# Earlier prefetch of stage 3's second weight block, with the scalar and vector engine orders around stages 2 and 3 rearranged to match

A Trainium2 kernel in raw Bass, reviewed for correctness before it was run.

## The reference

~~~python
import jax, jax.numpy as jnp
from jax import lax
import numpy as np
D_MODEL = 1024
BATCH = 1
SEQ = 512
DEPTH = 1
D_CONV = D_MODEL
CONV_WIDTH = 3
HEAD_DIM = 64
N_HEADS = D_MODEL // HEAD_DIM
N_KV_HEADS = N_HEADS // 8
GROUP = N_HEADS // N_KV_HEADS
WINDOW = 128
BLOCK = 128
N_BUCKETS = 32
MAX_DISTANCE = 128
D_FF = 4 * D_MODEL
EPS = 1e-6
NEG_INF = -1e30
Q_COLS = N_HEADS * HEAD_DIM
KV_COLS = N_KV_HEADS * HEAD_DIM
IN_COLS = 3 * D_CONV + Q_COLS + 2 * KV_COLS + 2 * D_MODEL
SPLITS = (D_CONV, 2 * D_CONV, 3 * D_CONV,
          3 * D_CONV + Q_COLS,
          3 * D_CONV + Q_COLS + KV_COLS,
          3 * D_CONV + Q_COLS + 2 * KV_COLS,
          3 * D_CONV + Q_COLS + 2 * KV_COLS + D_MODEL)
kernel_name = "hybrid_conv_swa_gated_block"
def rmsnorm(x, g):
    xf = x.astype(jnp.float32)
    y = xf * lax.rsqrt(jnp.mean(xf * xf, axis=-1, keepdims=True) + EPS)
    return (y * g.astype(jnp.float32)).astype(x.dtype)
def t5_causal_bucket(dist):
    n = np.maximum(dist, 0)
    max_exact = N_BUCKETS // 2
    ratio = np.log(np.maximum(n, max_exact).astype(np.float32) / max_exact) / np.log(MAX_DISTANCE / max_exact)
    large = max_exact + (ratio * (N_BUCKETS - max_exact)).astype(np.int32)
    large = np.minimum(large, N_BUCKETS - 1)
    return np.where(n < max_exact, n, large).astype(np.int32)
def short_conv(u, w):
    c = u.shape[-1]
    return lax.conv_general_dilated(
        u, w[:, None, :].astype(u.dtype), window_strides=(1,),
        padding=[(CONV_WIDTH - 1, 0)],
        dimension_numbers=("NWC", "WIO", "NWC"),
        feature_group_count=c)
def sliding_window_attention(q, k, v, sinks, rel_bias):
    b, t = q.shape[0], q.shape[1]
    nb = t // BLOCK
    qb = q.reshape(b, nb, BLOCK, N_KV_HEADS, GROUP, HEAD_DIM)
    pad = ((0, 0), (BLOCK, 0), (0, 0), (0, 0))
    kp = jnp.pad(k, pad).reshape(b, nb + 1, BLOCK, N_KV_HEADS, HEAD_DIM)
    vp = jnp.pad(v, pad).reshape(b, nb + 1, BLOCK, N_KV_HEADS, HEAD_DIM)
    kb = jnp.concatenate([kp[:, :-1], kp[:, 1:]], axis=2)
    vb = jnp.concatenate([vp[:, :-1], vp[:, 1:]], axis=2)
    s = jnp.einsum("bnqkgd,bnskd->bnkgqs", qb, kb).astype(jnp.float32) * (HEAD_DIM ** -0.5)
    qi = np.arange(BLOCK)[:, None]
    kj = np.arange(2 * BLOCK)[None, :]
    dist = qi + BLOCK - kj
    in_window = (dist >= 0) & (dist < WINDOW)
    bias = rel_bias.astype(jnp.float32)[t5_causal_bucket(dist)]
    bias = jnp.transpose(bias, (2, 0, 1)).reshape(N_KV_HEADS, GROUP, BLOCK, 2 * BLOCK)
    key_pos = np.arange(nb)[:, None] * BLOCK + kj - BLOCK
    mask = in_window[None] & (key_pos >= 0)[:, None, :]
    s = jnp.where(mask[:, None, None], s + bias, NEG_INF)
    sink = jnp.broadcast_to(sinks.astype(jnp.float32).reshape(N_KV_HEADS, GROUP, 1, 1),
                            s.shape[:-1] + (1,))
    p = jax.nn.softmax(jnp.concatenate([s, sink], axis=-1), axis=-1)[..., :-1]
    o = jnp.einsum("bnkgqs,bnskd->bnqkgd", p.astype(vb.dtype), vb)
    return o.reshape(b, t, N_HEADS * HEAD_DIM)
def setup_inputs(seed: int = 0) -> dict:
    key = jax.random.key(seed)
    ks = jax.random.split(key, 14)
    f32 = jnp.float32
    nrm = lambda k, shape, scale: jax.random.normal(k, shape, f32) * scale
    return {
        "x": nrm(ks[0], (BATCH, SEQ, D_MODEL), 1.0),
        "attn_norm_g": 1.0 + nrm(ks[1], (DEPTH, D_MODEL), 0.05),
        "w_in": nrm(ks[2], (DEPTH, D_MODEL, IN_COLS), D_MODEL ** -0.5),
        "conv_w": nrm(ks[3], (DEPTH, CONV_WIDTH, D_CONV), CONV_WIDTH ** -0.5),
        "w_conv_out": nrm(ks[4], (DEPTH, D_CONV, D_MODEL), D_CONV ** -0.5),
        "attn_sinks": nrm(ks[5], (DEPTH, N_HEADS), 0.5),
        "rel_bias": nrm(ks[6], (N_BUCKETS, N_HEADS), 0.5),
        "w_attn_out": nrm(ks[7], (DEPTH, Q_COLS, D_MODEL), Q_COLS ** -0.5),
        "w_o": nrm(ks[8], (DEPTH, D_MODEL, D_MODEL), D_MODEL ** -0.5),
        "mlp_norm_g": 1.0 + nrm(ks[9], (DEPTH, D_MODEL), 0.05),
        "w_up": nrm(ks[10], (DEPTH, D_MODEL, D_FF), D_MODEL ** -0.5),
        "w_down": nrm(ks[11], (DEPTH, D_FF, D_MODEL), D_FF ** -0.5),
        "final_norm_g": 1.0 + nrm(ks[12], (D_MODEL,), 0.05),
    }
def reference(x, attn_norm_g, w_in, conv_w, w_conv_out, attn_sinks, rel_bias, w_attn_out, w_o,
              mlp_norm_g, w_up, w_down, final_norm_g):
    b, t, _ = x.shape
    for l in range(DEPTH):
        h = rmsnorm(x, attn_norm_g[l])
        proj = h @ w_in[l]
        u_b, u_c, u_x, q, k, v, g_conv, g_attn = jnp.split(proj, SPLITS, axis=-1)
        y_conv = (u_b * short_conv(u_c * u_x, conv_w[l])) @ w_conv_out[l]
        attn = sliding_window_attention(
            q.reshape(b, t, N_HEADS, HEAD_DIM),
            k.reshape(b, t, N_KV_HEADS, HEAD_DIM),
            v.reshape(b, t, N_KV_HEADS, HEAD_DIM),
            attn_sinks[l], rel_bias)
        y_attn = attn @ w_attn_out[l]
        mixed = jax.nn.sigmoid(g_conv) * y_conv + jax.nn.sigmoid(g_attn) * y_attn
        x = x + mixed @ w_o[l]
        h2 = rmsnorm(x, mlp_norm_g[l])
        x = x + jnp.square(jax.nn.relu(h2 @ w_up[l])) @ w_down[l]
    return rmsnorm(x, final_norm_g)
_drawn_inputs = setup_inputs
def setup_inputs(seed=0):
    import zlib
    import numpy as np
    out = dict(_drawn_inputs(seed))
    spreads = {}
    factors = {'attn_sinks': 8.0}
    for name, (base, spread) in spreads.items():
        noise = np.random.default_rng([zlib.crc32(name.encode()), seed]).standard_normal(out[name].shape)
        drawn = base * np.exp(spread * noise) if base else spread * noise
        out[name] = __import__('jax').numpy.asarray(drawn.astype(out[name].dtype))
    for name, factor in factors.items():
        out[name] = (out[name] * factor).astype(out[name].dtype)
    return out
~~~

## The kernel before

This version passed the check below.

Parts that the change does not touch are left out, as marked.

~~~python
from contextlib import ExitStack
import numpy as np
import concourse.bass as bass
from concourse import mybir
F32 = mybir.dt.float32
F32R = mybir.dt.float32r
ALU = mybir.AluOpType
ACT = mybir.ActivationFunctionType
P = 128
D = 1024
T = 512
KT = D // P
TB = T // P
HEADS, KV, HD = 16, 2, 64
QUADS = 4
WINDOW, BUCKETS, MAX_DIST = 128, 32, 128
FF = 4 * D
EPS, NEG = 1e-6, -1e30
SCALE = HD ** -0.5
COL_B, COL_C, COL_X, COL_Q = 0, D, 2 * D, 3 * D
COL_KV = 4 * D
COL_GC = COL_KV + 2 * KV * HD
COL_GA = COL_GC + D
SC = 256
S_KV, S_Q = 0, 1
S_MIX = S_Q + 4
S_OUT = S_MIX + 3 * 4
STAGES = 12
M1, N2, M6, M5, M7, M3, N4 = range(7)
MOVING = ("B11", "B21", "T2", "T1", "T3", "B22", "T4")
# ... lines 31 to 54 left out
KINDS = (["kv"] + ["q"] * 4 + ["c", "x", "b"] * 4 + ["gc"] * 4)
FREES = {"kv": "AD", "q": "AD", "c": "AA", "x": "DD", "b": "DD", "gc": "AA"}
# ... lines 57 to 62 left out
PARTED = [0, 1] + list(range(3, STAGES, 2))
def part_no(s, i):
    return 7 * PARTED.index(s) + i
def alone(s):
# ... lines 67 to 71 left out
def slot_of(s, i):
    return part_no(s, i) % 3
def home_of(s, name):
    if name == "T4":
# ... lines 76 to 98 left out
def build(nc, x, attn_norm_g, w_in, conv_w, w_conv_out, attn_sinks, rel_bias, w_attn_out, w_o,
          mlp_norm_g, w_up, w_down, final_norm_g, out):
    ctx = ExitStack()
    with ctx:
# ... lines 103 to 146 left out
        rbc = place("rbc", [P, TB, P], offset=ty_at + 4 * T)
        zc11, zc12, zc22 = (place(n, [P, 4, 2 * P], offset=o) for n, o in
                            (("zc11", ta_at), ("zc12", tz_at), ("zc22", ty_at)))
        b2_sum, b1_sum = (place(n, [P, 4, 2 * P], offset=two_at + 6 * KT * T + o) for n, o in
                          (("b2_sum", 0), ("b1_sum", KT * T)))
        m2_sum, m1_sum = (place(n, [P, 4, 2 * P], offset=o) for n, o in (("m2_sum", ta_at), ("m1_sum", tz_at)))
        gfin = place("gfin", [P, D], offset=ty_at)
        BUF = 4 * 2048
# ... lines 155 to 196 left out
        bias_rows = nc.dram_tensor("bias_rows", (HEADS, 3 * P), F32)
        h_sums = nc.dram_tensor("h_sums", (4, 2, P, 8 * P), F32)
        pair = [ctx.enter_context(nc.psum_tensor(f"pair{i}", [P, 2, T], F32)) for i in range(4)]
# ... lines 200 to 203 left out
        B_SC, B_PT, B_PV, B_VT = 2, 4, 6, 7
        def sem(name):
            return ctx.enter_context(nc.semaphore(name))
# ... lines 207 to 239 left out
        copied, summed, relu_done = sem("copied"), sem("summed"), sem("relu_done")
        squared, s_sum, s_hi, s_lo = sem("squared"), sem("s_sum"), sem("s_hi"), sem("s_lo")
        prod, drained, gfin_in = sem("prod"), sem("drained"), sem("gfin_in")
        passed = sem("passed")
# ... lines 244 to 272 left out
        HS = (M7, M6, M5, M3)
# ... lines 274 to 282 left out
            return {M1: a_part(s, 0, 0), N2: a_part(s, 0, 1), M6: sum_of(s, 2), M5: sum_of(s, 1),
                    M7: a_part(s, 1, 0), M3: a_part(s, 0, 1), N4: a_part(s, 1, 1)}[i]
        def gate_part(i):
            if i in (M6, M5, M3):
                return {M6: (g_hi, g_lo), M5: (s_hi_tile[2], s_lo_tile[2]), M3: (s_hi_tile[0], s_lo_tile[0])}[i]
            a, b = {M1: (0, 0), N2: (0, 1), M7: (1, 0), N4: (1, 1)}[i]
            return [four_of(h[:, part, :, :], a, b) for part in range(2)]
        def four(r):
            return pair[r][:, :, :].rearrange("p a (b n) -> p (a b) n", b=2)
        def early(b):
            return 0 if b < 2 else 1
        block = ctx.enter_context(nc.Block())
        @block.sync
        def _(sp):
            def load_chunk(c, step, it, src):
                its = [it] if isinstance(it, int) else range(it.first, it.end)
                backs = [raw_back(c + step * i) for i in its]
                n = raw_slot(c + step * first_of(it))
                assert all(raw_slot(c + step * i) == n for i in its)
                if backs[0] is not None:
                    wait_apart(sp, lo_ready, at(lambda v: v - min(backs) + 1, c, step, it))
                dst = raw[n][:, :].rearrange("p (k n) -> p k n", k=src.shape[1])
                sp.dma_start(dst, src).then_inc(raw_in[n], 16)
            def load_t(s, step, it, w, col):
                v = w.rearrange("(k p) n -> p k n", p=P)
                for a in range(2):
                    load_chunk(2 * s + a, 2 * step, it, v[:, 4 * a:4 * a + 4, cols(col, SC)])
            for b in range(TB):
                sp.dma_start(xn[:, b, :], x[b * P:(b + 1) * P, :]).then_inc(x_in[b], 16)
            load_t(S_KV, 0, 0, w_in, COL_KV)
            load_t(S_Q, 0, 0, w_in, COL_Q)
            for i in range(1, 3):
                load_t(S_Q + i, 0, 0, w_in, COL_Q + SC * i)
            sp.wait_ge(ext_step, 1 + BUCKETS)
            sp.dma_start(bias_rows[:, :], ext[:, :]).then_inc(bias_out, 16)
            sp.wait_ge(bias_out, 16)
            sp.wait_ge(xt_ready, TB)
            band = bass.AP(bias_rows, 0, [[1, P], [3 * P, HEADS], [1, 2 * P]])
            sp.dma_start(bias[:, :, :], band).then_inc(bias_in, 16)
            load_t(S_Q + 3, 0, 0, w_in, COL_Q + SC * 3)
            with sp.Fori(0, 4) as n:
                it = Pass(n, 0, 4)
                load_t(S_MIX, 3, it, w_in, n * SC + COL_C)
                load_t(S_MIX + 1, 3, it, w_in, n * SC + COL_X)
                load_t(S_MIX + 2, 3, it, w_in, n * SC + COL_B)
            def load_block(s, kh, nh):
                name = f"B{kh + 1}{nh + 1}"
                done = {"B11": b11_in, "B22": b22_in, "B12": b12_in, "B21": b21_in}[name]
                sp.dma_start(home_rows(home_of(s, name)), weights(s, kh, nh)).then_inc(done, 16)
            def load_conv_gate(n):
                load_t(S_OUT + n, 0, 0, w_in, n * SC + COL_GC)
            def load_sum(k):
                for part, t in enumerate(gate_part(HS[k])):
                    sp.dma_start(f32(t[:, :, :]), h_sums[k, part, :, :].rearrange("p (k n) -> p k n", k=4)
                                 ).then_inc(hs_in[k], 16)
            def load_residual(i):
                sp.dma_start(res[:, 2 * i:2 * i + 2, :], x[2 * P * i:2 * P * i + 2 * P, :].rearrange(
                    "(b p) n -> p b n", p=P)).then_inc(res_in[i], 16)
            def load_blocks(s):
                wait_used(sp, s - 1, M1)
                load_block(s, 0, 0)
                wait_used(sp, s - 1, N2)
                load_block(s, 0, 1)
                wait_used(sp, s - 1, M5)
                load_block(s, 1, 0)
                wait_used(sp, s - 1, M3)
                load_block(s, 1, 1)
            load_conv_gate(0)
            load_conv_gate(1)
            wait_strip(sp, S_OUT - 1)
            load_block(0, 0, 1)
            load_block(0, 0, 0)
            load_conv_gate(2)
            wait_strip(sp, S_OUT)
            load_block(0, 1, 0)
            load_conv_gate(3)
            wait_strip(sp, S_OUT + 3)
            load_block(0, 1, 1)
            sp.wait_ge(hs_out, 16 * 8)
            load_sum(0)
            load_sum(1)
            load_blocks(1)
            load_blocks(2)
            load_sum(2)
            load_sum(3)
            wait_used(sp, 2, M1)
            load_block(3, 0, 0)
            wait_used(sp, 2, N2)
            load_block(3, 0, 1)
            load_block(3, 1, 0)
            wait_used(sp, 2, M5)
            load_residual(0)
            wait_used(sp, 2, M7)
            load_residual(1)
            wait_used(sp, 2, M3)
            load_block(3, 1, 1)
            for s in range(4, STAGES):
                load_blocks(s)
            sp.wait_ge(squared, 4 * ((STAGES - 4) // 2 - 1) + 2)
            sp.dma_start(gfin[:, :], bass.AP(final_norm_g.tensor, 0, [[0, P], [1, D]])).then_inc(gfin_in, 16)
            def store(eng, b, ch):
                eng.dma_start(out[b * P:(b + 1) * P, 512 * ch:512 * ch + 512],
                              res[:, b, 512 * ch:512 * ch + 512]).then_inc(out_done, 16)
            for b, late in ((0, 1), (0, 0), (1, 1), (1, 0), (2, 1), (2, 0), (3, 1)):
                if late:
                    sp.wait_ge(out_late, b + 1)
                    store(sp, b, 1 - early(b))
                else:
                    sp.wait_ge(out_early[b], 1)
                    store(sp, b, early(b))
            sp.wait_ge(out_done, 16 * 2 * TB)
        @block.gpsimd
        def _(pool):
            g = nc.gpsimd
            g.memset(ident[:, :], 0.0).then_inc(ident_step, 1)
            g.memset(eps[:, :], EPS).then_inc(ident_step, 1)
            pool.wait_ge(ident_step, 2)
            g.affine_select(out=ident[:, :], in_=ident[:, :], compare_op=ALU.not_equal, fill=1.0, base=0,
                            pattern=[[-1, P]], channel_multiplier=1).then_inc(ident_step, 1)
            pool.wait_ge(x_in[TB - 1], 16)
            with nc.allow_non_contiguous_dma("a table of 32 x 16"):
                pool.dma_start(rbt[:, :], rel_bias.rearrange("b h -> h b")).then_inc(table_in, 16)
            pool.dma_start(sink[:, :], bass.AP(attn_sinks.tensor, 0, [[0, P], [1, HEADS]])).then_inc(table_in, 16)
            g.memset(ext[:, :], NEG).then_inc(ext_step, 1)
            pool.wait_ge(table_in, 16 * 2)
            pool.wait_ge(ext_step, 1)
            bucket = t5_bucket(np.arange(WINDOW))
            for b in range(BUCKETS):
                dist = np.flatnonzero(bucket == b)
                m0, n = 2 * P - 1 - int(dist[-1]), len(dist)
                g.tensor_copy(ext[:, m0:m0 + n], rbt[:, b:b + 1].to_broadcast([HEADS, n])).then_inc(ext_step, 1)
            for t in (pr[:, :, :, 0:P], f32(vs[:, 0, :, :, :]), tz[:, :, 0:2]):
                g.memset(t, 0.0).then_inc(zeroed, 1)
            for k in range(4):
                pool.wait_ge(hs_ready, k + 1)
                for part, t in enumerate((hs_hi[k], hs_lo[k])):
                    pool.dma_start(h_sums[k, part, :, :], f32(t[:, :, :]).rearrange("p k n -> p (k n)")
                                   ).then_inc(hs_out, 16)
            for s in range(STAGES):
                pool.wait_ge(b12_in, 16 * (s + 1))
                pool.dma_start(home_rows(home_of(s, "T3")), weights(s, 1, 1), accum_op=ALU.add).then_inc(t3_in, 16)
                if s == 0:
                    wait_strip(pool, S_OUT)
                elif s == 3:
                    pool.wait_ge(mix_f, 3)
                else:
                    wait_used(pool, s - 1, M7)
                pool.dma_start(home_rows(home_of(s, "T1")), weights(s, 0, 0)).then_inc(t1_base, 16)
                pool.wait_ge(t1_base, 16 * (s + 1))
                pool.dma_start(home_rows(home_of(s, "T1")), weights(s, 0, 1), accum_op=ALU.add).then_inc(t1_in, 16)
            def gain(b):
                pool.wait_ge(ss3_ready, b + 1)
                ch = early(b)
                r = res[:, b, 512 * ch:512 * ch + 512]
                g.tensor_tensor(r, r, gfin[:, 512 * ch:512 * ch + 512], ALU.mult).then_inc(gained, 1)
            pool.wait_ge(gfin_in, 16)
            gain(0)
            gain(1)
        N_ZEROED = 3
        @block.tensor
        def _(pe):
            mm = nc.tensor.matmul
            def transposed_strip(s, step, it, t, tstep, rhs, hooks={}, k_wait=None,
                                 bank_wait=None, by_chunk=False, swapped=False):
                first = first_of(it)
                w = wgt[weight_slot(s + step * first)][:, :, :].rearrange("p c (k n) -> p c k n", k=KT)
                quarters = [(j, e) for j in range(2) for e in range(2)]
                if by_chunk:
                    quarters = [(j, e) for e, j in quarters]
                for q, (j, e) in enumerate(quarters):
                    if e == 0 and t + tstep * first > 0:
                        who = FREES[KINDS[t - 1 + tstep * first]][j]
                        wait(pe, (free_act if who == "A" else free_dve)[j],
                             at(lambda v: frees(who, j, v), t - 1, tstep, it))
# ... lines 457 to 582 left out
            def up_product(s, i, fresh, between=None):
# ... lines 584 to 591 left out
                for kind in range(3):
                    if kind == 0:
                        pe.wait_ge(m_hi, n + 1)
                        if s < 2:
                            pe.wait_ge(s_hi, part_no(s, i) + 1)
                        elif s == 2 and i in HS:
                            pe.wait_ge(hs_in[HS.index(i)], 32)
                        elif s == 4:
                            pe.wait_ge(h2_split, i + 1)
                    elif kind == 1:
                        if s < 2:
                            pe.wait_ge(s_lo, part_no(s, i) + 1)
                        elif s == 4:
                            pe.wait_ge(h2_ready, i + 1)
# ... lines 606 to 617 left out
            def product(s, i, fresh, between=None):
# ... lines 619 to 624 left out
                for at_, (b, kind) in enumerate(order):
                    if b == 0:
                        if kind == 0:
                            pe.wait_ge(m_hi, n + 1)
                            pe.wait_ge(s_hi, part_no(s, i) + 1)
                        elif kind == 1:
                            pe.wait_ge(s_lo, part_no(s, i) + 1)
                        else:
                            pe.wait_ge(m_lo, n + 1)
# ... lines 634 to 738 left out
        def _(act):
# ... lines 740 to 851 left out
            def conv_gate_of(n, j):
                act.wait_ge(half_ready[j], S_OUT + n + 1)
                a(gco[:, 2 * n + j, :], bank[j][:, :], ACT.Sigmoid).then_inc(free_act[j], 1)
            def attn_gate_of(at_):
                if at_ < 3:
                    act.wait_ge(summed, 7 + at_)
                    z = (zc11, zc22, zc12)[at_]
                    a(z[:, :, :], z[:, :, :], ACT.Sigmoid).then_inc(sga, 1)
                else:
# ... lines 861 to 877 left out
            def s_high(s, i):
                at_ = part_no(s, i)
                if i in (M1, N2, N4):
                    if s == 0:
                        for j in range(2):
                            act.wait_ge(free_dve[j], frees("D", j, S_OUT - 1))
                    elif s == 1:
                        act.wait_ge(pv_out, QUADS * TB)
                    elif s == 3:
                        act.wait_ge(mix_f, {M1: 1, N4: 2, N2: 3}[i])
                    else:
                        act.wait_ge(squared, 4 * ((s - 5) // 2) + {M1: 1, N4: 2, N2: 3}[i])
                else:
                    act.wait_ge(s_sum, 4 * PARTED.index(s) + {M7: 1, M6: 2, M5: 3, M3: 4}[i])
                if at_ < 3:
                    act.wait_ge(pv_out, QUADS * TB)
                elif s == 3 and i in (M1, N2):
                    wait_used(act, 2, M5 if i == M1 else M3)
                else:
                    wait_used(act, PARTED[(at_ - 3) // 7], (at_ - 3) % 7)
                a(s_hi_tile[slot_of(s, i)][:, :, :], part_source(s, i)[:, :, :], ACT.Copy).then_inc(s_hi, 1)
            def copy_out(s, dst, i, scale=1.0):
                act.wait_ge(prod, 14 * s + 2 * i + 2)
                if s == 0:
                    act.wait_ge(conv1, 6 * TB)
                    for j in range(2):
                        act.wait_ge(free_dve[j], frees("D", j, S_OUT - 1))
                elif s < 3:
                    act.wait_ge(summed, 3 * (s - 1) + {M1: 1, M5: 2, M6: 3}[i])
                elif i in (M1, M6):
                    act.wait_ge(s_lo, part_no(s - 1, {M1: M6, M6: M5}[i]) + 1)
                a(dst[:, :, :], four(region(s, i))[:, :, :], ACT.Copy, scale=scale).then_inc(copied, 1)
            probs_hi(3, 2)
            hi_chunks(S_OUT + 1)
            act.wait_ge(logits, QUADS * TB)
            conv_gate_of(0, 0)
            lo_share(3, 2)
            probs_hi(3, 3)
            conv_gate_of(0, 1)
            lo_share(3, 3)
            hi_chunks(S_OUT + 2)
            s_high(0, M1)
            conv_gate_of(1, 0)
            conv_gate_of(1, 1)
            hi_chunks(S_OUT + 3)
            conv_gate_of(2, 0)
            conv_gate_of(2, 1)
            high_part(0, M1)
            s_high(0, N2)
            s_high(0, M6)
            conv_gate_of(3, 0)
            high_part(0, N2)
            conv_gate_of(3, 1)
            high_part(0, M6)
            copy_out(0, zc11, M1)
            s_high(0, M5)
            high_part(0, M5)
            s_high(0, M7)
            copy_out(0, zc12, M6, -1.0)
            high_part(0, M7)
            s_high(0, M3)
            high_part(0, M3)
            copy_out(0, zc22, M5)
            s_high(0, N4)
            high_part(0, N4)
            s_high(1, M1)
            high_part(1, M1)
            s_high(1, N2)
            high_part(1, N2)
            s_high(1, M6)
            high_part(1, M6)
            copy_out(1, zc11, M1)
            s_high(1, M5)
            high_part(1, M5)
            s_high(1, M7)
            copy_out(1, zc12, M6, -1.0)
            high_part(1, M7)
            s_high(1, M3)
            high_part(1, M3)
            copy_out(1, zc22, M5)
            s_high(1, N4)
            high_part(1, N4)
            high_part(2, M1)
            wait_used(act, 1, N4)
            a(four_of(ao, 1, 0)[:, :, :], four(region(1, N4))[:, :, :], ACT.Copy).then_inc(ao_copied, 1)
            high_part(2, N2)
            high_part(2, M6)
            copy_out(2, zc11, M1)
            high_part(2, M5)
            copy_out(2, zc12, M6, -1.0)
            attn_gate_of(0)
            high_part(2, M7)
            high_part(2, M3)
            copy_out(2, zc22, M5)
            s_high(3, M1)
            high_part(2, N4)
            attn_gate_of(1)
            high_part(3, M1)
            attn_gate_of(2)
            s_high(3, N2)
            high_part(3, N2)
            attn_gate_of(3)
            a(rms3[:, 1, 0:1], eps[:, :], ACT.Sqrt)
            def raw_corner(at_, dst, j, r):
                act.wait_ge(rt_ready, at_ + 1)
                for k in range(4):
                    a(dst[:, k, :], four(r)[:, k, :], ACT.Copy,
                      scale=pcol[:, g2 + 4 * j + k:g2 + 4 * j + k + 1]).then_inc(h2_raw, 1)
            def h2_high(i):
                src = {M1: h2_a11, N2: h2_a12, N4: h2_a22}.get(i, h2_sum[i])
                if i in (M1, N2, N4):
                    act.wait_ge(h2_raw, {M1: 4, N2: 12, N4: 8}[i])
                else:
                    act.wait_ge(h2_sums, {M7: 1, M6: 2, M5: 3, M3: 4}[i])
                if i in (M5, M3):
                    act.wait_ge(h2_ready, {M5: M1, M3: N2}[i] + 1)
                a(h2_hi[i][:, :, :], src[:, :, :], ACT.Copy).then_inc(h2_split, 1)
            def square_part(n, b, ch, ready):
                act.wait_ge(drained, ready)
                wait(act, ss2_ready, n)
                a(ty[:, 0, :], res[:, b, 512 * ch:512 * ch + 512], ACT.Square,
                  accum_out=ss2[:, ch, b:b + 1]).then_inc(ss2_ready, 1)
            def square(s, at_):
                src, i, j = ((zc11, 0, 0), (zc22, 1, 1), (zc12, 0, 1), (zc11, 1, 0))[at_]
                act.wait_ge(relu_done, 4 * ((s - 4) // 2) + at_ + 1)
                if at_ == 0:
                    act.wait_ge(s_lo, part_no(s - 1, N4) + 1)
                a(a_part(s, i, j), src[:, :, :], ACT.Square).then_inc(squared, 1)
            def sum_squares(b, ch, part):
                a(tz[:, 0, 0:512], res[:, b, 512 * ch:512 * ch + 512], ACT.Square,
                  accum_out=ss3[:, part, b:b + 1]).then_inc(ss3_ready, 1)
            def early_squares(b):
                act.wait_ge(drained, drained_before(STAGES - 1) + (2 if b < 2 else 5))
                wait(act, ss3_ready, b)
                sum_squares(b, early(b), 0)
            s_high(3, M6)
            high_part(3, M6)
            s_high(3, M5)
            high_part(3, M5)
            s_high(3, M7)
            high_part(3, M7)
            raw_corner(0, h2_a11, 0, 0)
            h2_high(M1)
            square_part(0, 0, 0, 2)
            square_part(1, 1, 0, 2)
            high_part(3, M3)
            s_high(3, M3)
            high_part(3, N4)
            s_high(3, N4)
            square_part(2, 2, 1, 5)
            square_part(3, 3, 1, 5)
            high_part(4, M1)
            raw_corner(1, h2_a22, 1, 0)
            raw_corner(2, h2_a12, 1, 3)
            h2_high(N2)
            for s in range(4, STAGES, 2):
                first = s == 4
                high_part(s, N2)
                if first:
                    square_part(4, 0, 1, 6)
                    square_part(5, 1, 1, 6)
                    raw_corner(3, h2_a21, 0, 2)
                high_part(s, M6)
                if first:
                    h2_high(M6)
                copy_out(s, zc11, M1)
                if first:
                    square_part(6, 2, 0, 7)
                    square_part(7, 3, 0, 8)
                    h2_high(M5)
                high_part(s, M5)
                if first:
                    act.wait_ge(rr2_step, 1)
                    a(rr2[:, 0, :], ss2[:, 2, :], ACT.Sqrt, bias=eps[:, :], scale=1.0 / D).then_inc(rr2_step, 1)
                if first:
                    h2_high(M7)
                else:
                    square(s, 0)
                high_part(s, M7)
                copy_out(s, zc12, M6, -1.0)
                if first:
                    act.wait_ge(rrow_t, 1)
                    a(rrow[:, :], bank[7], ACT.Copy).then_inc(rrow_ready, 1)
                    h2_high(M3)
                    h2_high(N4)
                    square(s, 0)
                s_high(s + 1, M1)
                high_part(s, M3)
                copy_out(s, zc22, M5)
                high_part(s, N4)
                square(s, 1)
# ... lines 1069 to 1081 left out
                if s + 2 >= STAGES:
                    act.wait_ge(s_lo, part_no(STAGES - 1, M5) + 1)
                    for b in range(2):
                        early_squares(b)
# ... lines 1086 to 1120 left out
        def _(dve):
# ... lines 1122 to 1308 left out
            with dve.Fori(1, TB) as n:
                mixer_block(n, Pass(n, 1, TB), n - 1)
            def sum_t2(s):
                if s:
                    wait_used(dve, s - 1, M6)
# ... lines 1314 to 1316 left out
                v.tensor_tensor(t2, b11, t3, ALU.add).then_inc(t_sum, 1)
            def sum_t4(s):
                if s == 0:
                    wait_strip(dve, S_OUT + 2)
# ... lines 1321 to 1337 left out
            def s_low(s, i):
                slot = slot_of(s, i)
                dve.wait_ge(s_hi, part_no(s, i) + 1)
                v.tensor_tensor(s_lo_tile[slot][:, :, :], part_source(s, i)[:, :, :], f32(s_hi_tile[slot][:, :, :]),
                                ALU.subtract).then_inc(s_lo, 1)
            def s3(s):
                if s == 0:
# ... lines 1345 to 1357 left out
            def s1(s):
                dve.wait_ge(s_sum, 4 * PARTED.index(s) + 2)
                if s == 1:
                    dve.wait_ge(s_lo, part_no(0, M5) + 1)
                v.tensor_tensor(sum_of(s, 1)[:, :, :], a_part(s, 0, 0), sum_of(s, 2)[:, :, :], ALU.add).then_inc(s_sum, 1)
            def s4(s):
                dve.wait_ge(s_sum, 4 * PARTED.index(s) + 3)
                dve.wait_ge(s_lo, part_no(s, N2) + 1)
                v.tensor_tensor(a_part(s, 0, 1), a_part(s, 0, 1), sum_of(s, 2)[:, :, :], ALU.add).then_inc(s_sum, 1)
            def drain(s, k, i, j, after, op):
# ... lines 1368 to 1405 left out
            def summed_to(s, z, i, j, part, gate):
                if s == 0:
                    dve.wait_ge(s_lo, part_no(0, part) + 1)
                elif s == 1:
                    dve.wait_ge(gated, gate)
# ... lines 1411 to 1421 left out
            def sum_c12(s):
                dve.wait_ge(prod, 14 * s + 2 * M3 + 2)
                v.tensor_tensor(summed_to(s, zc12, 0, 1, M3, 4)[:, :, :], zc12[:, :, :], four(region(s, M3)),
                                ALU.add).then_inc(summed, 1)
            def gate_conv(at_):
# ... lines 1427 to 1436 left out
            def merge(at_):
                z, i, j = ((zc11, 0, 0), (zc22, 1, 1), (zc12, 0, 1), (zc11, 1, 0))[at_]
                if at_ == 0:
                    dve.wait_ge(s_lo, part_no(1, N4) + 1)
                    dve.wait_ge(gated, 4)
                elif at_ == 3:
                    dve.wait_ge(ao_copied, 1)
                dve.wait_ge(sga, at_ + 1)
                v.tensor_tensor(z[:, :, :], z[:, :, :], four_of(ao, i, j), ALU.mult).then_inc(merge_step, 1)
                dve.wait_ge(merge_step, at_ + 1)
                v.tensor_tensor(four_of(mixed, i, j), z[:, :, :], four_of(gco, i, j), ALU.add).then_inc(mix_f, 1)
            def relu(s, at_):
                z, src, i = ((zc11, zc11, 0), (zc22, zc22, 1), (zc12, zc12, 0), (zc11, four(region(s, N4)), 1))[at_]
                if at_ < 3:
                    dve.wait_ge(summed, 3 * up_no(s) + at_ + 1)
                else:
                    dve.wait_ge(prod, 14 * s + 2 * N4 + 2)
                    dve.wait_ge(squared, 4 * ((s - 4) // 2) + 1)
                factors = rrow[:, 2 * P * i:2 * P * i + 2 * P].rearrange("p (a n) -> p a n", a=1).to_broadcast([P, 4, 2 * P])
                v.scalar_tensor_tensor(out=z[:, :, :], in0=src[:, :, :], scalar=0.0, in1=factors, op0=ALU.max,
                                       op1=ALU.mult).then_inc(relu_done, 1)
            probs_lo(3, 2)
            lo_chunks(S_OUT + 1)
            attention_out(3, 2)
            probs_lo(3, 3)
            attention_out(3, 3)
            lo_chunks(S_OUT + 2)
            s3(0)
            s2(0)
            s1(0)
            s_low(0, M1)
            lo_chunks(S_OUT + 3)
            sum_t2(0)
            low_part(0, M1)
            s_low(0, N2)
            s4(0)
            s_low(0, M6)
            sum_t4(0)
            low_part(0, N2)
            s3(1)
            s2(1)
            low_part(0, M6)
            s_low(0, M5)
            s1(1)
            sum_c11(0)
            low_part(0, M5)
            s_low(0, M7)
            low_part(0, M7)
            s_low(0, M3)
            low_part(0, M3)
            s_low(0, N4)
            sum_t2(1)
            sum_c22(0)
            low_part(0, N4)
            s_low(1, M1)
            sum_c12(0)
            low_part(1, M1)
            s_low(1, N2)
            gate_conv(0)
            sum_t4(1)
            low_part(1, N2)
            s4(1)
            gate_conv(1)
            s_low(1, M6)
            low_part(1, M6)
            s_low(1, M5)
            sum_c11(1)
            low_part(1, M5)
            s_low(1, M7)
            gate_conv(2)
            low_part(1, M7)
            s_low(1, M3)
            gate_conv(3)
            low_part(1, M3)
            s_low(1, N4)
            sum_c22(1)
            low_part(1, N4)
            sum_t2(2)
            sum_c12(1)
            low_part(2, M1)
            sum_t4(2)
            low_part(2, N2)
            low_part(2, M6)
            sum_c11(2)
            low_part(2, M5)
            merge(0)
            low_part(2, M7)
            low_part(2, M3)
            sum_t2(3)
            s_low(3, M1)
            sum_c22(2)
            low_part(2, N4)
            merge(1)
            sum_t4(3)
            sum_c12(2)
            low_part(3, M1)
            merge(2)
            s_low(3, N2)
            merge(3)
            s3(3)
            s2(3)
            low_part(3, N2)
            dve.wait_ge(res_in[0], 16)
            drain(3, 0, 0, 0, M1, ALU.add)
            s_low(3, M6)
            s1(3)
            low_part(3, M6)
            s4(3)
            s_low(3, M5)
            drain(3, 1, 0, 0, N2, ALU.add)
            low_part(3, M5)
            s_low(3, M7)
            drain(3, 2, 0, 1, M6, ALU.subtract)
            low_part(3, M7)
            dve.wait_ge(res_in[1], 16)
            drain(3, 3, 1, 1, M5, ALU.add)
            h2_low(M1)
            low_part(3, M3)
            s_low(3, M3)
            drain(3, 4, 1, 1, M7, ALU.subtract)
            low_part(3, N4)
            s_low(3, N4)
            sum_t2(4)
            drain(3, 5, 0, 1, M3, ALU.add)
            low_part(4, M1)
            drain_n4(3, 0)
            sum_t4(4)
            drain_n4(3, 1)
            h2_low(N2)
            low_part(4, N2)
            h2_s3_s2()
            h2_s1_s4()
            h2_low(M6)
            low_part(4, M6)
            token_sums()
            h2_low(M5)
            token_factors()
            low_part(4, M5)
            sum_c11(4)
            h2_low(M7)
            low_part(4, M7)
            dve.wait_ge(rrow_ready, 1)
            relu(4, 0)
            h2_low(M3)
            h2_low(N4)
            s_low(5, M1)
            sum_t2(5)
            low_part(4, M3)
            def factor(b):
                dve.wait_ge(root3_done, b + 1)
                v.reciprocal(rms3[:, 2, b:b + 1], rms3[:, 1, b:b + 1]).then_inc(fin_step, 1)
            def gain(b):
                dve.wait_ge(ss3_ready, b + 1)
                ch = early(b)
                r = res[:, b, 512 * ch:512 * ch + 512]
                v.tensor_tensor(r, r, gfin[:, 512 * ch:512 * ch + 512], ALU.mult).then_inc(gained_late, 1)
            def scale_late(b):
                dve.wait_ge(fin_step, b + 1)
                ch = 1 - early(b)
                r = res[:, b, 512 * ch:512 * ch + 512]
                v.scalar_tensor_tensor(out=r, in0=r, scalar=rms3[:, 2, b:b + 1], in1=gfin[:, 512 * ch:512 * ch + 512],
                                       op0=ALU.mult, op1=ALU.mult).then_inc(out_late, 1)
            for s in range(4, STAGES, 2):
                last = s + 2 > STAGES - 1
                if s > 4:
                    drain(s - 1, 5, 1, 0, N4, ALU.add)
                    low_part(s, N2)
                    low_part(s, M6)
                    sum_c11(s)
                    relu(s, 0)
                    low_part(s, M5)
                    low_part(s, M7)
                    s_low(s + 1, M1)
                    low_part(s, M3)
                    sum_t2(s + 1)
                sum_c22(s)
                low_part(s, N4)
                relu(s, 1)
                sum_t4(s + 1)
                sum_c12(s)
                relu(s, 2)
                low_part(s + 1, M1)
                relu(s, 3)
                s_low(s + 1, N2)
                s3(s + 1)
                s2(s + 1)
                low_part(s + 1, N2)
# ... lines 1624 to 1646 left out
                else:
                    sum_t2(s + 2)
                    drain(s + 1, 4 + more, 0, 1, M3, ALU.add)
                    low_part(s + 2, M1)
                    sum_t4(s + 2)
            factor(0)
            dve.wait_ge(gfin_in, 16)
# ... lines 1654 to 1666 left out
INPUTS = ["x", "attn_norm_g", "w_in", "conv_w", "w_conv_out", "attn_sinks", "rel_bias", "w_attn_out", "w_o",
          "mlp_norm_g", "w_up", "w_down", "final_norm_g"]
def kernel(**inputs):
# ... lines 1670 to 1673 left out
    for name in INPUTS:
        v = np.ascontiguousarray(inputs[name])
        arrays[f"in_{name}"] = v
        t = nc.dram_tensor(f"in_{name}", v.shape, mybir.dt.from_np(v.dtype), kind="ExternalInput").ap()
        drop = name in ("x", "w_in", "w_conv_out", "w_attn_out", "w_o", "w_up", "w_down")
        args.append(t.rearrange("a b c -> (a b) c") if drop else t)
    result = nc.dram_tensor("out_0", (1, T, D), F32, kind="ExternalOutput").ap()
# ... lines 1681 to 1684 left out
~~~

## The change

The change shortens the handover from the attention-gate product (stage 2) to the output projection (stage 3). The sync queue fetches stage 3's B12 as soon as stage 1's operand splits are finished, so T3 and the sums T2 and T4 can be formed while stage 2 is still multiplying. The scalar engine runs the gate sigmoids and the M7 weight split ahead of some copies. The vector engine forms T2 and T4 of stage 3 earlier and splits B21 before computing the second operand sum.

~~~diff
--- before.py
+++ after.py
@@ -364,12 +364,13 @@
             load_blocks(1)
             load_blocks(2)
             load_sum(2)
             load_sum(3)
+            sp.wait_ge(s_lo, part_no(1, N4) + 1)
+            load_block(3, 0, 1)
             wait_used(sp, 2, M1)
             load_block(3, 0, 0)
             wait_used(sp, 2, N2)
-            load_block(3, 0, 1)
             load_block(3, 1, 0)
             wait_used(sp, 2, M5)
             load_residual(0)
             wait_used(sp, 2, M7)
@@ -963,21 +964,21 @@
             high_part(2, N2)
             high_part(2, M6)
             copy_out(2, zc11, M1)
             high_part(2, M5)
-            copy_out(2, zc12, M6, -1.0)
             attn_gate_of(0)
             high_part(2, M7)
+            copy_out(2, zc12, M6, -1.0)
             high_part(2, M3)
             copy_out(2, zc22, M5)
             s_high(3, M1)
             high_part(2, N4)
             attn_gate_of(1)
             high_part(3, M1)
             attn_gate_of(2)
             s_high(3, N2)
+            attn_gate_of(3)
             high_part(3, N2)
-            attn_gate_of(3)
             a(rms3[:, 1, 0:1], eps[:, :], ACT.Sqrt)
             def raw_corner(at_, dst, j, r):
                 act.wait_ge(rt_ready, at_ + 1)
                 for k in range(4):
@@ -1519,24 +1520,24 @@
             low_part(2, M6)
             sum_c11(2)
             low_part(2, M5)
             merge(0)
+            sum_t2(3)
             low_part(2, M7)
+            sum_t4(3)
             low_part(2, M3)
-            sum_t2(3)
             s_low(3, M1)
             sum_c22(2)
             low_part(2, N4)
             merge(1)
-            sum_t4(3)
             sum_c12(2)
             low_part(3, M1)
             merge(2)
             s_low(3, N2)
             merge(3)
             s3(3)
+            low_part(3, N2)
             s2(3)
-            low_part(3, N2)
             dve.wait_ge(res_in[0], 16)
             drain(3, 0, 0, 0, M1, ALU.add)
             s_low(3, M6)
             s1(3)
~~~

## The check

The check is the build for the chip, then a run in the instruction-level simulator with its race detector on. The run must end, and the outputs must be finite and agree with the reference within bounds. The ways it can end:

A. it passes
B. a data race: two accesses to the same memory (SBUF, PSUM or DRAM) that nothing orders, a PSUM bank conflict among them
C. a semaphore race: a wait that different increments can meet, or an increment or clear that is not ordered with a wait and can change what the wait sees
D. deadlock or hang: instructions wait on each other for ever, whether the build finds the cycle, the simulator stops, or the run times out
E. NaN or inf turns up in an output or on the way
F. wrong values: finite, but they differ from the reference by more than the check allows
G. a read of memory that was never written or still holds another tile's data, or an access out of bounds
H. the build refuses the kernel: no space, an operand or instruction that the hardware rules do not allow, or a check of the builder such as low-precision accumulation
I. the chip stops the program with an error

## The review, before the run

**B12 prefetch, semaphore `b12_in`.** This is the place that deserves the least trust.
- `load_block` gives every B12 load `.then_inc(b12_in, 16)`. The pool queue waits `b12_in, 16 * (s + 1)`, which is 48 for stage 2 and 64 for stage 3.
- Before the change, the stage 3 load followed `wait_used(sp, 2, N2)`. PE cannot finish N2 of stage 2 before M1's low part. `low_part(2, M1)` follows `sum_t2(2)` on DVE, and T2 is built from T3. T3's accumulate is issued after pool's wait for 48. The fourth load was therefore ordered after that wait.
- Now the only guards are `wait_used(sp, 1, M5)` and `wait_used(sp, 1, M3)` inside `load_blocks(2)` and `s_lo >= part_no(1, N4) + 1`, which is 14.
- `s_low(1, N4)` precedes `sum_t2(2)` on DVE. It depends on `s_high(1, N4)`, which waits for `pv_out` and for product M5 of stage 1. No shown wait in that chain needs B12 of stage 2.
- Nothing visible orders the third B12 load, or pool's wait for 48, before the fourth load's increments. The wait can formally be met by increments of either load.
- The Trainium skill's DMA page says DMAs from one issuing queue do not complete in FIFO order, and that two in flight on one semaphore can satisfy a wait too early.
- In time, about four products separate the two loads, so the values would probably be right. A detector that works on ordering would still object. The kernel's separate `x_in[b]`, `res_in[i]`, `hs_in[k]` and `raw_in[n]` are consistent with that rule.

**`t3_in`.** The same weakness follows if nothing orders stage 3's increment after stage 2's. Pool can issue stage 3's accumulate before DVE has waited for stage 2's T3. `wait_used(pool, 1, M7)` and `t1_base` do not order that DVE wait.

**Home of stage 3's B12.** `home_of` is not shown. The `s_lo` guard suggests a region holding stage 1's operands or sums. `b2_sum` and `b1_sum` together are 8192 bytes, one `BUF`. Count 14 covers ACT's split reads through `s_hi` and DVE's earlier reads. If the home were stage 2's B21 place instead, the load would overwrite a live operand. The new guard makes that less likely.

**`sum_t2(3)` on DVE.** It waits for M6 of stage 2, and `low_part(2, M6)` is already earlier in the order. B11 needs only M1 of stage 2, and T3 needs pool work that does not wait on later DVE work. No cycle was found.

**`sum_t4(3)`.** It now precedes `low_part(2, M3)`, `low_part(2, N4)` and `merge(1)`. A wait in its unshown body for stage 2's N4 or for `mix_f` 2 would deadlock. The loop places `sum_t4(s + 1)` before `sum_c12(s)`, which suggests that T4 does not wait for N4 of the previous stage. B21 for stage 3 needs only N2 of stage 2, so it can arrive.

**ACT order.** Splitting M7 before `copy_out(2, zc12, M6, -1.0)` matches the order used in stages 4 and up. `attn_gate_of(0)` needs `summed` 7 from `sum_c11(2)`, which precedes `merge(0)`. The orders of `copied` (zc11, zc12, zc22) and of `sga` are unchanged, so their counts hold. `attn_gate_of(3)` does not depend on `high_part(3, N2)`, which now follows it.

**`s2(3)` after `low_part(3, N2)`.** The `s_sum` order is unchanged (9, then 10). `s_high(3, M6)` already comes after `high_part(3, N2)` on ACT. T4 is still formed before B21's low split.

**Shapes and numerics.** No arithmetic, dtype or tile shape changed. NaN, bounds and build-rule faults have no new source in the diff.

Chances: A 33%, B 9%, C 44%, D 9%, E 0.5%, F 2%, G 1%, H 1%, I 0.5%.

Forecast: C

## The result

The version failed with a semaphore race.

~~~text
SemaphoreRace: SP (I-316) increments semaphore 180:b12_in from 48 to 64 and is not ordered after Pool (I-482)'s wait for it >= 48, which can be met by SP (I-306) (incremented it to 48) and also by this update: on hardware the wait may pass after either.
~~~

## The repair

A later version passed the same check. Against the failing version:

~~~diff
--- before.py
+++ after.py
@@ -360,18 +360,19 @@
             load_block(0, 1, 1)
             sp.wait_ge(hs_out, 16 * 8)
             load_sum(0)
             load_sum(1)
             load_blocks(1)
             load_blocks(2)
             load_sum(2)
             load_sum(3)
             sp.wait_ge(s_lo, part_no(1, N4) + 1)
+            sp.wait_ge(t3_in, 16 * 3)
             load_block(3, 0, 1)
             wait_used(sp, 2, M1)
             load_block(3, 0, 0)
             wait_used(sp, 2, N2)
             load_block(3, 1, 0)
             wait_used(sp, 2, M5)
             load_residual(0)
             wait_used(sp, 2, M7)
             load_residual(1)
~~~

## Why

**The counter.** `load_block` ends every B12 load with `.then_inc(done, 16)`, where `done` is `b12_in`. The sync queue issues one such load per stage, so stages 0 to 3 raise the semaphore to 16, 32, 48 and 64. Pool runs `pool.wait_ge(b12_in, 16 * (s + 1))` once per stage. The wait for 48 is its trip `s == 2`.

In the tool's message, I-306 raises the semaphore to 48, so it is stage 2's B12 load inside `load_blocks(2)`. I-316 raises it from 48 to 64, so it is the moved `load_block(3, 0, 1)`.

**What ordered them before.** The load stood after `wait_used(sp, 2, N2)`. That wait needs products of stage 2. Stage 2's M1 needs a low weight part, and `low_part(2, M1)` follows `sum_t2(2)` in the vector queue. `sum_t2` computes `v.tensor_tensor(t2, b11, t3, ALU.add)`, so it needs stage 2's T3. Pool forms that T3 by an accumulating DMA issued after its wait for 48. The fourth increment therefore came after Pool's third wait. Parts of this chain lie in lines left out, but the earlier version passed the check.

**What is left after the move.** The sync queue now passes these guards between the two loads:
- `wait_used(sp, s - 1, M5)` and `wait_used(sp, s - 1, M3)` with `s` equal to 2, which concern stage 1;
- `sp.wait_ge(s_lo, part_no(1, N4) + 1)`, which is 7 × 1 + 6 + 1 = 14 and also concerns stage 1.

None of them needs stage 2's B12 to have landed or Pool to have passed its wait. A legal order of events is that both loads are in flight, or both done, while Pool has not yet passed its wait for 48. Either load's increments can then meet that wait, which is what the message says. The `s_lo` guard concerns stage 1's operand splits and says nothing about Pool's wait for 48.

**The repair.** It adds one line, `sp.wait_ge(t3_in, 16 * 3)`, in front of the moved load. Pool raises `t3_in` by 16 with the accumulate that it issues after each `b12_in` wait. A count of 48 needs all three accumulates of stages 0 to 2. Stage 3's accumulate cannot contribute, because Pool must first see `b12_in` at 64, which only the load behind this wait can bring. So 48 proves that Pool has passed its wait and that stage 2's B12 load had completed when it did.

This is a cure and not a silencing: the early increment can no longer happen. It also keeps part of the prefetch, since the load still stands ahead of `wait_used(sp, 2, M1)`.

The scalar and vector reorderings have nothing to do with the fault. The repair leaves them all in place, and the repaired version passes.

**Not settled.** The body of `sum_t2` is partly left out, so the vector engine's own wait on `t3_in` cannot be read. The repair adds no order from that engine to the sync queue, and the passing run reported nothing there. Whether the failing version also had a race on `t3_in` is open. Its output values are not shown either.

## On a chip

It could do harm: the DMA page of the Trainium skill says that a DMA's sixteen increments arrive as separate engines finish, so two DMAs in flight on one semaphore can fill a wait before the first has fully landed. Pool could then accumulate onto a B12 that has not fully landed, and T3 could be wrong. Several waits on the progress of stage 1 separate the two loads, so this is probably rare; no chip run is shown.

## The review in hindsight

The forecast was right and named the exact pair. The step that decided it was writing out the counts, 48 for stage 2 and 64 for stage 3, and then asking what had kept the fourth load behind Pool's third wait. The review traced the old order through `wait_used(sp, 2, N2)`, `low_part(2, M1)`, `sum_t2(2)` and T3. It then found that "Nothing visible orders the third B12 load, or pool's wait for 48, before the fourth load's increments."

It also did not take the new `s_lo` guard as proof. It computed 14 and saw that no shown wait behind that count needs stage 2's B12.

One point went further than the evidence. Under `t3_in` the review says "The same weakness follows", because Pool may issue stage 3's accumulate before the vector engine's wait. The repair does not add an order to that wait, yet the check passed. That suspicion is unconfirmed.

## What to carry to other kernels

When a load moves earlier, list every wait on the semaphore it increments, and not only the readers of its destination. The old position may have ordered its increment after another engine's earlier wait through a long chain. A new guard that protects the memory need not restore that order. Waiting on something the other engine issues only after its own wait can restore it, if nothing else can meet the count waited for, as with `t3_in` here.
